# A change to a kernel

A Trainium2 kernel in Tile for eight cores. Each change is traced through the code before it is run; then its result is given, and at the end why.

## The inputs

From the reference program:

~~~python
D_MODEL = 1024
BATCH = 1
SEQ = 512
DEPTH = 1
CTX_LEN = 256
GRID_W = 64
CONV_DIM = D_MODEL
CONV_K = 31
SSM_EXPAND = 2
SSM_INNER = SSM_EXPAND * D_MODEL
SSM_HEAD_DIM = 64
SSM_HEADS = SSM_INNER // SSM_HEAD_DIM
SSM_GROUPS = 8
SSM_HPG = SSM_HEADS // SSM_GROUPS
SSM_STATE = 128
SSM_CONV_K = 5
SSM_CHUNK = 128
SSM_GN = SSM_GROUPS * SSM_STATE
XBC_DIM = SSM_INNER + 2 * SSM_GN
D_FF = 4 * D_MODEL
N_BRANCH = 2
COL_XBC = 0
COL_DT = COL_XBC + XBC_DIM
COL_Z = COL_DT + 2 * SSM_HEADS
COL_GLU = COL_Z + SSM_INNER
COL_GATE = COL_GLU + 2 * CONV_DIM
PROJ_DIM = COL_GATE + N_BRANCH * D_MODEL
EPS = 1e-6
kernel_name = "hybrid_conformer_ssd_prefix_dit_block"
F32 = jnp.float32
_first_inputs = setup_float32
_narrow_inputs = setup_float32
~~~

The reference program's inputs, by name, type and shape, before any split over the cores:

~~~text
x: bfloat16 [1, 512, 1024]
c: bfloat16 [1, 1024]
ctx: bfloat16 [1, 256, 1024]
c_ctx: bfloat16 [1024]
w_ada: bfloat16 [1, 1024, 6144]
b_ada: bfloat16 [1, 6144]
norm1_w: bfloat16 [1, 1024]
norm2_w: bfloat16 [1, 1024]
w_in: bfloat16 [1, 1024, 10304]
conv_dw_w: bfloat16 [1, 31, 1024]
conv_dw_b: bfloat16 [1, 1024]
conv_ln_w: bfloat16 [1, 1024]
conv_ln_b: bfloat16 [1, 1024]
w_conv_out: bfloat16 [1, 1024, 1024]
b_conv_out: bfloat16 [1, 1024]
ssm_conv_w: bfloat16 [1, 5, 4096]
ssm_conv_b: bfloat16 [1, 4096]
ssm_dt_bias: bfloat16 [1, 2, 32]
ssm_a_log: bfloat16 [1, 2, 32]
ssm_d: bfloat16 [1, 32]
ssm_norm_w: bfloat16 [1, 2048]
w_ssm_out: bfloat16 [1, 2048, 1024]
w_o: bfloat16 [1, 1024, 1024]
w_mlp1: bfloat16 [1, 1024, 4096]
w_mlp2: bfloat16 [1, 4096, 1024]
final_norm_w: bfloat16 [1024]
~~~

## The kernel

This version passes the check below. Parts that the changes do not touch are left out, as marked.

~~~python
from concourse import mybir, bass
AF = mybir.ActivationFunctionType
ALU = mybir.AluOpType
BF = mybir.dt.bfloat16
F32 = mybir.dt.float32
AX8 = ("core_a", "core_b", "hbm")
GRP = [list(range(8))]
EPS = 1e-6
RSQ = AF.Abs_reciprocal_sqrt
NPE = 9
DG31 = [(0, 3), (3, 2), (5, 4)]
SPL = [0, 640, 608, 544, 640, 640]
NEG = -1.0e30
COL_DT, COL_Z, COL_GLU, COL_GATE = 4096, 4160, 6208, 8256
def input_shard_spec():
    return {
        "w_conv_out": (None, None, AX8),
        "w_ssm_out": (None, None, AX8),
        "w_o": (None, None, AX8),
        "w_mlp1": (None, None, AX8),
        "w_mlp2": (None, AX8, None),
        "conv_dw_w": (None, None, AX8),
# ... lines 23 to 31 left out
def kernel(tc, ins, outs):
    ET = mybir.EngineType
    with tc.manual_schedule(engines={ET.PE, ET.Activation, ET.DVE, ET.SP}):
        body(tc, ins, outs)
def body(tc, ins, outs):
    nc = tc.nc
    V, S, G, T, Q = nc.vector, nc.scalar, nc.gpsimd, nc.tensor, nc.sync
    out = outs[0]
    nstream = [0]
    def coll(dst, src, dst_sync=None, **pat):
        nstream[0] += 1
        red = "reduce" in pat
        dsync = dst if dst_sync is None else dst_sync
        with tc.collective(replica_groups=GRP, shared_outs=[dsync], shared_ins=[src] if red else [],
                           sems=1, stream="s%d" % nstream[0]) as cc:
            (recv,) = cc.sems
            n = cc.remote_dma_broadcast_einops(dst, src, remote_sem=recv, **pat)
            cc.wait_inc(recv, n, acquire=[dsync], acquire_for_writing=[src] if red else [])
    with tc.sbuf_pool(name="sb", bufs=1) as sb, tc.psum_pool(name="ps", bufs=8) as pp:
        share = {"xpad": "g2b", "xn0": "uT", "xn1": "t1", "xn2": "uT", "xn3": "t1", "XR": "xsb", "XL": "wGb", "XC": "wGa", "acc": "wada1", "yall0": "xsb", "yall1": "wbig", "x1a0": "hT", "x1a1": "wxs", "oall0": "dg31", "oall1": "xp",
                 "mall0": "wada2", "sacc": "yz", "saccb": "un", "saccg": "offs", "mall1": "wada1", "part0": "wz", "part1": "xw", "fin0": "Lsum", "fin1": "Mt", "fin2": "wada2", "fin3": "wada1", "oall2": "xsb", "oall3": "wbig", "hid0": "dg5", "hid1": "wB"}
        def st(shape, dt, name):
            return sb.tile(shape, dt, name=name, tag=share.get(name, name))
        def pst():
            return pp.tile([128, 512], F32, name="ps", tag="ps")
        def pst_bf():
            return pp.tile([128, 1024], BF, name="psb", tag="ps")
# ... lines 59 to 68 left out
        S.activation(out=tbl[:, 3:4], in_=epst[0:1, :], func=AF.Tanh)
# ... lines 70 to 83 left out
        def win(tile, off, n):
            Q.dma_start(out=tile[:], in_=ins["w_in"][0, :, bass.ds(pid * n + off, n)].rearrange("(k p) c -> p k c", p=128))
# ... lines 86 to 106 left out
        def warm(n):
            pw = pst()
            for i in range(n):
                T.matmul(pw[:], lhsT=zz[:, 0:128], rhs=zz[:], start=True, stop=True)
        warm(6)
        pA = pst_bf()
        T.transpose(pA[:, 0:16], vecA[:], ident[0:16, 0:16])
        vA = st([128, 26], F32, "vA")
        V.tensor_copy(out=vA[:, 0:16], in_=pA[:, 0:16])
        csil = st([128, 8, 2], BF, "csil")
        tc2 = st([128, 16], F32, "tc2")
        S.activation(out=tc2[:], in_=vA[:, 0:16], func=AF.Tanh, scale=0.5)
        S.activation(out=tbl[:, 0:1], in_=epst[0:1, :], func=RSQ)
        V.scalar_tensor_tensor(out=csil[:].rearrange("p k n -> p n k"), in0=tc2[:].rearrange("p (n k) -> p n k", n=2), scalar=1.0, in1=vA[:, 0:16].rearrange("p (n k) -> p n k", n=2), op0=ALU.add, op1=ALU.mult)
        warm(6)
        ssx = st([128, 2, 6], F32, "ssx")
        rx = st([128, 6], F32, "rx")
        junk = st([128, 768], BF, "junk")
        junk2 = st([128, 512], BF, "junk2")
        hT = st([128, 8, 768], BF, "hT")
        def sq_tile(t):
            n = SPL[t]
            if n == 0:
                V.scalar_tensor_tensor(out=hT[:, 0:2, 0:512], in0=xsb[:, t, :].rearrange("p (a b) -> p a b", a=2), scalar=1.0 / 1024, in1=xsb[:, t, :].rearrange("p (a b) -> p a b", a=2), op0=ALU.mult, op1=ALU.mult, accum_out=ssx[:, 1, t:t + 1])
                S.activation(out=rx[:, t:t + 1], in_=ssx[:, 1, t:t + 1], func=RSQ, bias=epst[:])
                return
            S.activation(out=junk[:, 0:n], in_=xsb[:, t, 0:n], func=AF.Square, scale=1.0 / 32, accum_out=ssx[:, 0, t:t + 1])
            V.scalar_tensor_tensor(out=junk2[:, 0:1024 - n], in0=xsb[:, t, n:1024], scalar=1.0 / 1024, in1=xsb[:, t, n:1024], op0=ALU.mult, op1=ALU.mult, accum_out=ssx[:, 1, t:t + 1])
        def rx_tiles(a, b):
            V.scalar_tensor_tensor(out=rx[:, a:b], in0=ssx[:, 0, a:b], scalar=EPS, in1=ssx[:, 1, a:b], op0=ALU.add, op1=ALU.add)
            S.activation(out=rx[:, a:b], in_=rx[:, a:b], func=RSQ)
        def diag_tile(t):
            V.tensor_scalar(out=xsb[:, t, :], in0=xsb[:, t, :], scalar1=rx[:, t:t + 1], scalar2=None, op0=ALU.mult)
        s1 = st([128, 8, 2], F32, "s1")
        def hT_mm(ps, tiles, j0):
            for j, t in enumerate(tiles):
                for kt in range(8):
                    T.transpose(ps[kt][:, (j0 + j) * 128:(j0 + j + 1) * 128], xsb[:, t, kt * 128:(kt + 1) * 128], ident[:])
        def hT_evac(ps, lo, w, n):
            for kt in range(8):
                p = ps[kt]
                if kt in (0, 2, 4, 5, 7):
                    V.tensor_scalar(out=hT[:, kt, lo:lo + w], in0=p[:, 0:w], scalar1=s1[:, kt, n:n + 1], scalar2=modA[:, kt, n:n + 1], op0=ALU.mult, op1=ALU.add)
                else:
                    S.activation(out=hT[:, kt, lo:lo + w], in_=p[:, 0:w], func=AF.Identity, scale=s1[:, kt, n:n + 1], bias=modA[:, kt, n:n + 1])
        sq_tile(0)
        sq_tile(1)
        diag_tile(0)
        T.transpose(pA[:, 16:18], vecA2[:], ident[0:2, 0:2])
        V.tensor_copy(out=vA[:, 16:18], in_=pA[:, 16:18])
# ... lines 157 to 164 left out
        V.scalar_tensor_tensor(out=modo[:], in0=pm[:, 0:4].rearrange("p (b n) -> p b n", b=2), scalar=0.5, in1=vA[:, 16:18].unsqueeze(2).to_broadcast([128, 2, 2]), op0=ALU.mult, op1=ALU.add)
        modA = st([128, 16, 2], F32, "modA")
        T.transpose(pA[:, 18:26], vecA3[:], ident[0:8, 0:8])
        V.tensor_copy(out=vA[:, 18:26], in_=pA[:, 18:26])
        coll(modA[:].rearrange("p (r b) n -> p r (b n)", r=8), modo[:].rearrange("p b n -> p (b n)"), repeat="R p f -> S p R f")
        wGa = st([128, 8, 128], BF, "wGa")
        wB = st([128, 8, 128], BF, "wB")
# ... lines 172 to 206 left out
        Q.dma_start(out=w2[:], in_=ins["w_mlp2"][0].rearrange("(k p) c -> p k c", p=128))
        wso = st([128, 16, 128], BF, "wso")
        Q.dma_start(out=wso[:], in_=ins["w_ssm_out"][0].rearrange("(k p) c -> p k c", p=128))
        w1 = st([128, 8, 512], BF, "w1")
        Q.dma_start(out=w1[:], in_=ins["w_mlp1"][0].rearrange("(k p) c -> p k c", p=128))
# ... lines 212 to 225 left out
        V.scalar_tensor_tensor(out=s1[:], in0=modA[:, 8:16, :], scalar=1.0, in1=vA[:, 18:26].unsqueeze(2).to_broadcast([128, 8, 2]), op0=ALU.add, op1=ALU.mult)
        ps = [pst_bf() for kt in range(8)]
        def keep(n):
            for i in range(n):
                T.transpose(ps[7][:, 512:640], zz[:, 0:128], ident[:])
# ... lines 231 to 236 left out
        S.activation(out=tbl[:, 1:2], in_=epst[0:1, :], func=AF.Tanh)
# ... lines 238 to 268 left out
        def inproj(i, ctx):
            p = pst()
            n, lo, dst = (256, 512, 518) if ctx else (512, 0, 2)
            for kt in range(8):
                T.matmul(p[:, 0:n], lhsT=wt[i](kt), rhs=hT[:, kt, lo:lo + n], start=(kt == 0), stop=(kt == 7))
            if True:
                S.activation(out=xp[:, i, dst:dst + n], in_=p[:, 0:n], func=AF.Copy)
            else:
                V.tensor_copy(out=xp[:, i, dst:dst + n], in_=p[:, 0:n])
        def hT_ctx(kts):
            for kt in kts:
                p = pst_bf()
                for j in range(2):
                    T.transpose(p[:, j * 128:(j + 1) * 128], xsb[:, 4 + j, kt * 128:(kt + 1) * 128], ident[:])
                if kt in (1, 3, 5, 7):
                    V.tensor_scalar(out=hT[:, kt, 512:768], in0=p[:, 0:256], scalar1=s1[:, kt, 1:2], scalar2=modA[:, kt, 1:2], op0=ALU.mult, op1=ALU.add)
                else:
                    S.activation(out=hT[:, kt, 512:768], in_=p[:, 0:256], func=AF.Identity, scale=s1[:, kt, 1:2], bias=modA[:, kt, 1:2])
# ... lines 287 to 292 left out
        V.tensor_copy(out=vC[:], in_=pC[:, 0:32])
        vCh = st([128, 31], F32, "vCh")
        V.tensor_scalar(out=vCh[:], in0=vC[:, 0:31], scalar1=0.5, scalar2=None, op0=ALU.mult)
        vCb = st([128, 31], BF, "vCb")
        V.tensor_copy(out=vCb[:], in_=vCh[:])
        dg31 = st([128, NPE, 128], BF, "dg31")
        def build31(lo, n):
            G.tensor_tensor(out=dg31[:, lo:lo + n, :], in0=ident[:].unsqueeze(1).to_broadcast([128, n, 128]), in1=vCb[:, lo:lo + n].unsqueeze(2).to_broadcast([128, n, 128]), op=ALU.mult)
        for lo, n in DG31[:2]:
            build31(lo, n)
        cB = st([128, 2, 4, 128], BF, "cB")
        V.tensor_copy(out=cB[0:64], in_=sel[0:64].unsqueeze(1).unsqueeze(3).to_broadcast([64, 2, 4, 128]))
        V.tensor_copy(out=cB[64:128], in_=mB[64:128].unsqueeze(2).to_broadcast([64, 2, 4, 128]))
        XL = st([128, 4, 2, 128], BF, "XL")
        V.tensor_copy(out=XL[:].rearrange("p c d q -> p c (d q)"), in_=mA[:].rearrange("p d q -> p (d q)").unsqueeze(1).to_broadcast([128, 4, 256]))
        tg = st([128, 512], BF, "tg")
        S.activation(out=tg[:], in_=pb[:], func=AF.Tanh, scale=0.5)
        for t in (4, 5):
            sq_tile(t)
        V.scalar_tensor_tensor(out=rx[:, 4:6], in0=ssx[:, 0, 4:6], scalar=EPS, in1=ssx[:, 1, 4:6], op0=ALU.add, op1=ALU.add)
# ... lines 313 to 317 left out
        V.scalar_tensor_tensor(out=up[:, :, 15:79], in0=tg[:].rearrange("p (s t) -> p s t", s=8), scalar=1.0, in1=pa[:].rearrange("p (s t) -> p s t", s=8), op0=ALU.add, op1=ALU.mult)
        for t in (4, 5):
            diag_tile(t)
        inproj(2, False)
        pB = pst_bf()
        T.transpose(pB[:, 0:20], vecB[0:20, :], ident[0:20, 0:20])
        vB = st([128, 48], F32, "vB")
        vBb = st([128, 20], BF, "vBb")
        V.tensor_copy(out=vBb[:], in_=pB[:, 0:20])
        dg5 = st([128, 20, 128], BF, "dg5")
        for lo in (10, 15, 0, 5):
            G.tensor_tensor(out=dg5[:, lo:lo + 5, :], in0=ident[:].unsqueeze(1).to_broadcast([128, 5, 128]), in1=vBb[:, lo:lo + 5].unsqueeze(2).to_broadcast([128, 5, 128]), op=ALU.mult)
        id16 = st([128, 16], BF, "id16")
        selS = st([128, 4, 16, 4], BF, "selS")
# ... lines 332 to 339 left out
        acc = st([128, 2, 512], F32, "acc")
        def taps(lo, hi):
            for j in range(lo, hi):
                a = acc[:, (j - NPE) % 2].rearrange("p (s t) -> p s t", s=8)
                if j == NPE:
                    V.tensor_scalar(out=a, in0=up[:, :, j:j + 64], scalar1=vCh[:, j:j + 1], scalar2=vC[:, 31:32], op0=ALU.mult, op1=ALU.add)
                elif j == NPE + 1:
                    V.tensor_scalar(out=a, in0=up[:, :, j:j + 64], scalar1=vCh[:, j:j + 1], scalar2=None, op0=ALU.mult)
                else:
                    V.scalar_tensor_tensor(out=a, in0=up[:, :, j:j + 64], scalar=vCh[:, j:j + 1], in1=a, op0=ALU.mult, op1=ALU.add)
        S.activation(out=tbl[:, 2:3], in_=epst[0:1, :], func=AF.Softplus)
        taps(NPE, NPE + 2)
        inproj(0, False)
        hT_ctx(range(8))
        XR = st([128, 4, 2, 4, 128], BF, "XR")
        for c in range(4):
            (S.copy if c < 1 else G.tensor_copy)(out=XR[:, c].rearrange("p d h q -> p (d h q)"), in_=cB[:].rearrange("p d h q -> p (d h q)"))
        inproj(1, False)
        taps(NPE + 2, NPE + 6)
        pdt = pst()
# ... lines 360 to 363 left out
        V.tensor_tensor(out=dtb[:], in0=pdt[:, 0:48].rearrange("p (t i) -> p t i", t=6), in1=smallb[:, 1, :].unsqueeze(1).to_broadcast([128, 6, 8]), op=ALU.add)
        dt = st([128, 6, 8], F32, "dt")
        S.activation(out=dt[:], in_=dtb[:], func=AF.Softplus)
        dtc = st([128, 4, 8], F32, "dtc")
        dta = st([128, 6, 8], F32, "dta")
        V.scalar_tensor_tensor(out=dta[:], in0=dt[:], scalar=-1.0, in1=aexp[:].unsqueeze(1).to_broadcast([128, 6, 8]), op0=ALU.mult, op1=ALU.mult)
        V.tensor_scalar(out=dtc[:], in0=dt[:, 0:4, :], scalar1=1e-30, scalar2=None, op0=ALU.max)
        lnd = st([128, 4, 8], F32, "lnd")
        S.activation(out=lnd[:], in_=dtc[:], func=AF.Ln)
        inproj(3, False)
        pB = pst_bf()
        T.transpose(pB[:, 0:48], vecB[0:48, :], ident[0:48, 0:48])
        inproj(2, True)
        taps(NPE + 6, NPE + 10)
        V.tensor_copy(out=vB[:], in_=pB[:, 0:48])
        pc = pst()
        cum6 = pc[:, 0:48].rearrange("p (t i) -> p t i", i=8)
        tot6 = pc[:, 48:96].rearrange("p (t i) -> p t i", i=8)
        T.matmul(cum6[:, :, 0:4], lhsT=tri[:, 0, :], rhs=dta[:, :, 0:4], start=True, stop=True)
        T.matmul(cum6[:, :, 4:8], lhsT=tri[:, 1, :], rhs=dta[:, :, 4:8], start=True, stop=True)
        T.matmul(tot6, lhsT=tri[:, 2, :], rhs=dta[:], start=True, stop=True)
        E = st([128, 112], F32, "E")
        cums = st([128, 12, 8], F32, "cums")
        V.tensor_copy(out=cums[:].rearrange("p t i -> p (t i)"), in_=pc[:, 0:96])
        ex = st([128, 6, 8], F32, "ex")
        V.tensor_tensor(out=ex[:], in0=cums[:, 6:12], in1=cums[:, 0:6], op=ALU.subtract)
        V.tensor_tensor(out=ex[:, 4, 0:4], in0=ex[:, 4, 0:4], in1=cums[:, 11, 0:4], op=ALU.add)
        V.tensor_tensor(out=ex[:, 5, 4:8], in0=ex[:, 5, 4:8], in1=cums[:, 10, 4:8], op=ALU.add)
        S.activation(out=E[:, 0:64].rearrange("p (u t i) -> p u t i", u=2, i=8), in_=pc[:, 0:96].rearrange("p (u t i) -> p u t i", u=2, i=8)[:, :, 0:4], func=AF.Exp)
        S.activation(out=E[:, 64:112], in_=ex[:].rearrange("p t i -> p (t i)"), func=AF.Exp)
# ... lines 394 to 396 left out
        V.tensor_copy(out=cv5[:, 0], in_=cum4)
        V.tensor_tensor(out=cv5[:, 1], in0=lnd[:].rearrange("p t (d h) -> p t d h", d=2), in1=cum4, op=ALU.subtract)
        r1 = st([128, 8, 2, 4], F32, "r1")
        V.tensor_copy(out=parts[:, :, :, 0:4], in_=cv[:])
        V.tensor_tensor(out=r1[:], in0=cv[:], in1=parts[:, :, :, 0:4], op=ALU.subtract)
        V.tensor_copy(out=parts[:, :, :, 4:8], in_=r1[:])
        V.tensor_tensor(out=parts[:, :, :, 8:12], in0=r1[:], in1=parts[:, :, :, 4:8], op=ALU.subtract)
        wgt = st([128, 6, 8], BF, "wgt")
        V.tensor_tensor(out=wgt[:], in0=E[:, 64:112].rearrange("p (t i) -> p t i", i=8), in1=dt[:], op=ALU.mult)
        inproj(0, True)
        inproj(1, True)
        pT = [pst_bf(), pst_bf()]
        for cd in range(8):
            T.transpose(pT[cd // 4][0:64, (cd % 4) * 128:(cd % 4 + 1) * 128], parts[:, cd].rearrange("p y a -> p (y a)"), ident[:])
        XC = st([32, 8, 128], BF, "XC")
# ... lines 412 to 415 left out
        for c in range(4):
            for d in range(2):
                (G if c > 1 and d == 1 else V).tensor_tensor(out=XR[0:32, c, d], in0=XC[:, 2 * c + d, :].unsqueeze(1).to_broadcast([32, 4, 128]), in1=cB[0:32, d], op=ALU.mult)
        taps(NPE + 10, NPE + 14)
        Lsum = st([128, 4, 4, 128], BF, "Lsum")
        def segs(c):
            Lt = []
            for d in range(2):
                pS = pst()
                T.matmul(pS[:], lhsT=XL[:, c, d, :], rhs=XR[:, c, d].rearrange("p h q -> p (h q)"), start=True, stop=True)
                L = sb.tile([128, 4, 128], BF, name="L", tag="L%d" % d, bufs=2)
                S.activation(out=L[:].rearrange("p h q -> p (h q)"), in_=pS[:], func=AF.Exp)
                Lt.append(L)
            G.tensor_tensor(out=Lsum[:, c], in0=Lt[0][:], in1=Lt[1][:], op=ALU.add)
# ... lines 430 to 441 left out
        V.tensor_tensor(out=acc[:, 0], in0=pu[:], in1=acc[:, 0], op=ALU.add)
        V.tensor_tensor(out=uc[:], in0=acc[:, 0], in1=acc[:, 1], op=ALU.add)
# ... lines 444 to 452 left out
        BT = st([128, 768], BF, "BT")
        CT = st([128, 512], BF, "CT")
# ... lines 455 to 457 left out
        S.activation(out=BT[:, 0:512], in_=p[:], func=AF.Silu, bias=vB[:, 20:21])
# ... lines 459 to 461 left out
        S.activation(out=BT[:, 512:768], in_=p[:, 0:256], func=AF.Silu, bias=vB[:, 20:21])
# ... lines 463 to 465 left out
        S.activation(out=CT[:], in_=p[:], func=AF.Silu, bias=vB[:, 21:22])
        xtok = st([128, 6, 256], BF, "xtok")
        def xsconv(pr):
            p = pst()
            T.matmul(p[:].rearrange("p (t c) -> p t c", t=2), lhsT=ones[0:1, :], rhs=xsb_row[:].unsqueeze(1).to_broadcast([1, 2, 256]), start=True, stop=False)
            for tt in range(2):
                t = pr * 2 + tt
                off = t * 128 if t < 4 else 516 + (t - 4) * 128
                for i in range(2):
                    o = p[:, tt * 256 + i * 128:tt * 256 + (i + 1) * 128]
                    for j in range(5):
                        T.matmul(o, lhsT=xp[:, i, off + j:off + j + 128], rhs=dg5[:, 5 * i + j, :], start=False, stop=(tt == 1 and i == 1 and j == 4))
            S.activation(out=xtok[:, pr * 2:pr * 2 + 2, :].rearrange("p t c -> p (t c)"), in_=p[:], func=AF.Silu)
        gts = [st([128, 512], BF, "g%d" % i) for i in range(2)]
        pgs = {}
        def gate_mm(k, lo, n, a, b):
            if a == 0:
                pgs[k, lo] = pst()
            for kt in range(a, b):
                T.matmul(pgs[k, lo][:, 0:n], lhsT=(wgs, wgc)[k][:, kt, :], rhs=hT[:, kt, lo:lo + n], start=(kt == 0), stop=(kt == 7))
        def gate(k, lo, n, a=0):
            if a or (k, lo) not in pgs:
                gate_mm(k, lo, n, a, 8)
            p = pgs[k, lo]
            g = gts[k][:, lo:lo + n]
            S.activation(out=g, in_=p[:, 0:n], func=AF.Tanh, scale=0.5)
            V.tensor_scalar(out=g, in0=g, scalar1=0.5, scalar2=0.5, op0=ALU.mult, op1=ALU.add)
# ... lines 493 to 495 left out
        def xweight(eng, t, d):
            eng.tensor_tensor(out=xw[:, t, d], in0=xtok[:, t, :].rearrange("p (h e) -> p h e", h=4),
                              in1=wgt[:, t, 4 * d:4 * d + 4].unsqueeze(2).to_broadcast([128, 4, 64]), op=ALU.mult)
# ... lines 499 to 505 left out
        for t in range(4):
            T.matmul(pcb[:, t * 128:(t + 1) * 128], lhsT=BT[:, t * 128:(t + 1) * 128], rhs=CT[:, t * 128:(t + 1) * 128], start=True, stop=True)
        cbT = st([128, 4, 128], BF, "cbT")
        S.activation(out=cbT[:].rearrange("p t q -> p (t q)"), in_=pcb[:], func=AF.Copy)
        Btok = st([128, 6, 128], BF, "Btok")
        pt = pst_bf()
        for t in range(6):
            T.transpose(pt[:, t * 128:(t + 1) * 128], BT[:, t * 128:(t + 1) * 128], ident[:])
        S.activation(out=Btok[:].rearrange("p t n -> p (t n)"), in_=pt[:, 0:768], func=AF.Copy)
        pt = pst_bf()
        for t in range(4):
            T.transpose(pt[:, t * 128:(t + 1) * 128], uc[:, t * 128:(t + 1) * 128], ident[:])
        ucv = st([128, 4, 128], BF, "ucv")
        S.activation(out=ucv[:].rearrange("p t c -> p (t c)"), in_=pt[:, 0:512], func=AF.Copy)
        Mt = st([128, 4, 4, 128], BF, "Mt")
        def decay_cb(t):
            V.tensor_tensor(out=Mt[:, t], in0=Lsum[:, t], in1=cbT[:, t, :].unsqueeze(1).to_broadcast([128, 4, 128]), op=ALU.mult)
# ... lines 523 to 527 left out
        bsta = st([128, 8, 24], F32, "bsta")
        coll(bsta[:], bst[:].rearrange("p t k -> p (t k)"), repeat="R p f -> S p R f")
        E2 = st([128, 3, 2, 4], F32, "E2")
        for i in range(3):
# ... lines 532 to 536 left out
        for t in (4, 5):
            T.matmul(pX[:], lhsT=Btok[:, t, :], rhs=xw[:, t].rearrange("p d h e -> p (d h e)"), start=(t == 4), stop=(t == 5))
        S.activation(out=Hst[:, 0].rearrange("p d c -> p (d c)"), in_=pX[:], func=AF.Copy)
        xweight(G, 1, 1)
        zs = st([128, 4, 256], BF, "zs")
        zp = {}
        def z_mm(t):
            if t % 2 == 0:
                zp[t // 2] = pst()
            tt = t % 2
            for kt in range(8):
                T.matmul(zp[t // 2][:, tt * 256:(tt + 1) * 256], lhsT=hT[:, kt, t * 128:(t + 1) * 128], rhs=wz[:, kt, :], start=(kt == 0), stop=(kt == 7))
        def z_act(pr):
            p = zp[pr]
            S.activation(out=zs[:, pr * 2:pr * 2 + 2, :].rearrange("p t c -> p (t c)"), in_=p[:], func=AF.Silu)
        pst_s = {}
        def state_mm(i):
            p = pst()
            pst_s[i] = p
            for d, t in ((0, i), (1, 3 - i)):
                T.matmul(p[:, d * 256:(d + 1) * 256], lhsT=Btok[:, t, :], rhs=xw[:, t, d].rearrange("p h e -> p (h e)"), start=True, stop=True)
        tmps = {}
        def state_mul(i):
            tmps[i] = sb.tile([128, 512], F32, name="stp", tag="stp", bufs=1)
            src = pX[:].rearrange("p (i e) -> p i e", i=8) if i == 0 else Hst[:, i].rearrange("p d (h e) -> p (d h) e", h=4)
            V.tensor_tensor(out=tmps[i][:].rearrange("p (i e) -> p i e", i=8), in0=src,
                            in1=E2[:, i].rearrange("p d h -> p (d h)").unsqueeze(2).to_broadcast([128, 8, 64]), op=ALU.mult)
        def state_add(i):
            V.tensor_tensor(out=Hst[:, i + 1].rearrange("p d c -> p (d c)"), in0=tmps[i][:], in1=pst_s[i][:], op=ALU.add)
        decay_cb(2)
        xweight(V, 3, 1)
        xweight(G, 2, 1)
        state_mul(0)
        z_mm(0)
        state_mm(0)
        z_mm(1)
        z_act(0)
        state_add(0)
        xweight(V, 2, 0)
        state_mm(1)
        state_mm(2)
        mv = st([128, 4, 2], F32, "mv")
        bview = bsta[:].rearrange("p r (t k) -> p t r k", t=4)
        for t in range(4):
            V.bn_aggr(out=mv[:, t, :], in_=bview[:, t])
        V.tensor_scalar(out=mv[:, :, 1], in0=mv[:, :, 1], scalar1=EPS, scalar2=None, op0=ALU.add)
        G.tensor_tensor(out=mv[:, :, 1], in0=mv[:, :, 1], in1=mhalf[:], op=ALU.pow)
        state_mul(1)
        decay_cb(3)
        state_add(1)
        nmr = st([128, 4], F32, "nmr")
        V.scalar_tensor_tensor(out=nmr[:], in0=mv[:, :, 0], scalar=-1.0, in1=mv[:, :, 1], op0=ALU.mult, op1=ALU.mult)
        un = st([128, 4, 128], BF, "un")
        for t in range(2):
            S.activation(out=un[:, t, :], in_=ucv[:, t, :], func=AF.Identity, scale=mv[:, t, 1:2], bias=nmr[:, t:t + 1])
        state_mul(2)
        vBn = st([128, 16], BF, "vBn")
        V.tensor_copy(out=vBn[:], in_=vB[:, 32:48])
        for k in range(4):
            G.tensor_tensor(out=wso[:, 4 * k:4 * k + 4, :], in0=wso[:, 4 * k:4 * k + 4, :], in1=vBn[:, 4 * k:4 * k + 4].unsqueeze(2).to_broadcast([128, 4, 128]), op=ALU.mult)
        state_add(2)
        z_mm(2)
        z_mm(3)
        ssy = st([128, 4], F32, "ssy")
        yT = [st([128, 516], BF, "yT%d" % i) for i in range(2)]
        yall = [st([128, 8, 516], BF, "yall%d" % i) for i in range(2)]
        offs = st([128, 4, 8, 64], BF, "offs")
        yz = st([128, 4, 256], BF, "yz")
        po, py = {}, {}
        def y_off(t):
            po[t] = pst()
            for d, i in ((0, t), (1, 3 - t)):
                T.matmul(po[t][:, d * 256:(d + 1) * 256], lhsT=CT[:, t * 128:(t + 1) * 128], rhs=Hst[:, i, d, :], start=True, stop=True)
            if t == 1:
                for i in range(8):
                    S.activation(out=offs[:, t, i, :], in_=po[t][:, i * 64:(i + 1) * 64], func=AF.Copy, scale=E[:, t * 8 + i:t * 8 + i + 1])
                return
            V.tensor_tensor(out=offs[:, t], in0=po[t][:].rearrange("p (i e) -> p i e", i=8), in1=E[:, t * 8:(t + 1) * 8].unsqueeze(2).to_broadcast([128, 8, 64]), op=ALU.mult)
        def y_diag(t):
            py[t] = pst()
            for h in range(4):
                o = py[t][:, h * 64:(h + 1) * 64]
                T.matmul(o, lhsT=dgD[:, h, :], rhs=xtok[:, t, h * 64:(h + 1) * 64], start=(h == 0), stop=False)
                T.matmul(o, lhsT=Mt[:, t, h, :], rhs=xtok[:, t, h * 64:(h + 1) * 64], start=False, stop=False)
        def y_sum(t):
            for d in range(2):
                T.matmul(py[t][:, 0:256], lhsT=ident[:], rhs=offs[:, t, 4 * d:4 * d + 4, :].rearrange("p h e -> p (h e)"), start=False, stop=(d == 1))
            V.tensor_tensor(out=yz[:, t, :], in0=py[t][:, 0:256], in1=zs[:, t, :], op=ALU.mult)
        def y_sq(t):
            S.activation(out=junk[:, 0:256], in_=yz[:, t, :], func=AF.Square, accum_out=ssy[:, t:t + 1])
        def y_out(t):
            pt = pst_bf()
            for i in range(2):
                T.transpose(pt[:, i * 128:(i + 1) * 128], yz[:, t, i * 128:(i + 1) * 128], ident[:])
            hf, lo = t // 2, (t % 2) * 128
            S.activation(out=yT[hf][:, 0:512].rearrange("p (i c) -> p i c", i=2)[:, :, lo:lo + 128], in_=pt[:, 0:256].rearrange("p (i c) -> p i c", i=2), func=AF.Copy)
            if t in (0, 3):
                sl = ssy[:, 2 * hf:2 * hf + 2]
                V.tensor_copy(out=yT[hf][:, 512:514], in_=sl)
                V.tensor_tensor(out=yT[hf][:, 514:516], in0=sl, in1=yT[hf][:, 512:514], op=ALU.subtract)
                coll(yall[hf][:], yT[hf][:], repeat="R p f -> S p R f")
        y_off(1)
        y_off(2)
        y_diag(1)
        pt = pst_bf()
        for t in range(2):
            T.transpose(pt[:, t * 128:(t + 1) * 128], un[:, t, :], ident[:])
        uT = st([128, 512], BF, "uT")
        ptu = pt
        uall = st([128, 8, 512], BF, "uall")
        def u_send(hf):
            tok = slice(hf * 256, (hf + 1) * 256)
            S.activation(out=uT[:, tok], in_=ptu[:, tok], func=AF.Silu, scale=vB[:, 22:23], bias=vB[:, 23:24])
            coll(uall[:, :, tok], uT[:, tok], repeat="R p f -> S p R f")
        u_send(0)
        z_act(1)
        y_diag(0)
        y_off(0)
        y_diag(2)
        gate_mm(0, 0, 256, 0, 4)
        y_sum(1)
        y_sum(0)
        y_diag(3)
        y_off(3)
        for t in range(2, 4):
            V.tensor_scalar(out=un[:, t, :], in0=ucv[:, t, :], scalar1=mv[:, t, 0:1], scalar2=mv[:, t, 1:2], op0=ALU.subtract, op1=ALU.mult)
        y_sq(1)
        y_out(1)
        gate_mm(0, 0, 256, 4, 8)
        y_sq(0)
        y_out(0)
        y_sum(2)
        gate_mm(1, 0, 256, 0, 4)
        y_sum(3)
        gate_mm(1, 0, 256, 4, 8)
        for t in range(2, 4):
            T.transpose(ptu[:, t * 128:(t + 1) * 128], un[:, t, :], ident[:])
        y_sq(2)
        y_sq(3)
        y_out(2)
        y_out(3)
        u_send(1)
        pm2 = pst()
        for k in range(4):
            for kt in range(8):
                T.matmul(pm2[:, k:k + 1], lhsT=wada2[:, kt, k, :], rhs=csil[:, kt, 0:1], start=(kt == 0), stop=(kt == 7))
        pxc = pst_bf()
        for t in range(4):
            T.transpose(pxc[:, t * 128:(t + 1) * 128], xcol[:, t, :], ident[:])
        gate(0, 0, 256)
        gate(1, 0, 256)
        modB = st([128, 4], F32, "modB")
        V.scalar_tensor_tensor(out=modB[:], in0=pm2[:, 0:4], scalar=0.5, in1=vB[:, 28:32], op0=ALU.mult, op1=ALU.add)
        modBa = st([128, 8, 4], F32, "modBa")
        coll(modBa[:], modB[:], repeat="R p f -> S p R f")
        s2 = st([128, 1], F32, "s2")
        V.scalar_tensor_tensor(out=s2[:], in0=modB[:, 2:3], scalar=1.0, in1=vB[:, 27:28], op0=ALU.add, op1=ALU.mult)
        gs2 = st([128, 1], F32, "gs2")
        V.tensor_tensor(out=gs2[:], in0=modB[:, 0:1], in1=s2[:], op=ALU.mult)
        xTo = st([128, 512], BF, "xTo")
        V.tensor_copy(out=xTo[:], in_=pxc[:, 0:512])
        xTs = st([128, 512], BF, "xTs")
        V.tensor_scalar(out=xTs[:], in0=pxc[:, 0:512], scalar1=s2[:], scalar2=None, op0=ALU.mult)
        t1 = st([128, 512], BF, "t1")
        def conv_out(hf):
            lo = hf * 256
            p = pst()
            for kt in range(8):
                T.matmul(p[:, 0:256], lhsT=wco[:, kt, :], rhs=uall[:, kt, lo:lo + 256], start=(kt == 0), stop=(kt == 7))
            return p
        def conv_gate(hf, p):
            tok = slice(hf * 256, (hf + 1) * 256)
            V.scalar_tensor_tensor(out=t1[:, tok], in0=p[:, 0:256], scalar=vB[:, 24:25], in1=gts[1][:, tok], op0=ALU.add, op1=ALU.mult)
        x1tt = st([128, 4, 128], BF, "x1tt")
        sst = st([128, 4], F32, "sst")
        x1a = [st([128, 8, 256], BF, "x1a%d" % i) for i in range(2)]
        mall = [st([128, 8, 256], BF, "mall%d" % i) for i in range(2)]
        sqa = [st([128, 8, 2], F32, "sqa%d" % i) for i in range(2)]
        hid = [st([128, 4, 256], BF, "hid%d" % i) for i in range(2)]
        part = [st([128, 2, 1024], BF, "part%d" % i) for i in range(2)]
        fin = [st([128, 1024], BF, "fin%d" % i) for i in range(4)]
        xpad = st([128, 1024], BF, "xpad")
        oall = [st([64, 8, 256], BF, "oall%d" % i) for i in range(4)]
        ov = out[0].rearrange("(h j s a) (b c) -> h j (a b) s c", h=2, j=2, s=8, c=256)
        r2s = {}
        def hold(*dsts):
            for d in dsts:
                V.memset(d, 0.0)
        tbl2 = st([1, 3], F32, "tbl2")
        def table(i, func):
            S.activation(out=tbl2[:, i - 2:i - 1], in_=epst[0:1, :], func=func)
        table(2, RSQ)
        def merge(hf, pt1, mid=None):
            tok = slice(hf * 256, (hf + 1) * 256)
            ya = yall[hf]
            ry = st([128, 2], F32, "ry%d" % hf)
            V.tensor_reduce(out=ry[:], in_=ya[:, :, 512:516].rearrange("p r (i t) -> p t r i", i=2), axis=mybir.AxisListType.XY, op=ALU.add)
            if hf == 1:
                shift_w1(0)
                shift_w1(1)
            S.activation(out=ry[:], in_=ry[:], func=RSQ, scale=1.0 / 2048, bias=epst[:])
            if hf == 0:
                table(3, AF.Tanh)
            if hf == 0:
                conv_gate(hf, pt1)
            ryp = st([128, 2, 2], BF, "ryp%d" % hf)
            V.tensor_copy(out=ryp[:, 0, :], in_=ry[:])
            V.tensor_tensor(out=ryp[:, 1, :], in0=ry[:], in1=ryp[:, 0, :], op=ALU.subtract)
            p = pst()
            prb = pst()
            for kk in range(16):
                if hf == 1 and kk == 4:
                    conv_gate(1, conv_out(1))
                if kk == 6 and mid is not None:
                    mid()
                if kk == 13:
                    for t in range(2):
                        for i in range(2):
                            T.matmul(prb[:, t * 128:(t + 1) * 128], lhsT=ryp[:, i, t:t + 1].to_broadcast([128, 128]), rhs=ident[:], start=(i == 0), stop=(i == 1))
                r, i = kk // 2, kk % 2
                T.matmul(p[:, 0:256], lhsT=wso[:, kk, :], rhs=ya[:, r, i * 256:(i + 1) * 256], start=(kk == 0), stop=(kk == 15))
            gsr = st([128, 256], F32, "gsr%d" % hf)
            V.tensor_tensor(out=gsr[:], in0=prb[:, 0:256], in1=gts[0][:, tok], op=ALU.mult)
            mT = st([128, 256], BF, "mT%d" % hf)
            V.tensor_tensor(out=mT[:], in0=p[:, 0:256], in1=gsr[:], op=ALU.mult)
            V.tensor_tensor(out=mT[:], in0=mT[:], in1=t1[:, tok], op=ALU.add)
            coll(mall[hf][:], mT[:], repeat="R p f -> S p R f")
        def w_out(hf):
            tok = slice(hf * 256, (hf + 1) * 256)
            p = pst()
            for kt in range(8):
                T.matmul(p[:, 0:256], lhsT=wo[:, kt, :], rhs=mall[hf][:, kt, :], start=(kt == 0), stop=(kt == 7))
            x1s = st([128, 256], BF, "x1s%d" % hf)
            V.scalar_tensor_tensor(out=x1s[:], in0=p[:, 0:256], scalar=gs2[:], in1=xTs[:, tok], op0=ALU.mult, op1=ALU.add)
            x1 = st([128, 256], BF, "x1%d" % hf)
            V.scalar_tensor_tensor(out=x1[:], in0=p[:, 0:256], scalar=modB[:, 0:1], in1=xTo[:, tok], op0=ALU.mult, op1=ALU.add)
            coll(x1a[hf][:], x1s[:], repeat="R p f -> S p R f")
            return x1
        def x1_rows(hf, x1):
            pt = pst_bf()
            for t in range(2):
                T.transpose(pt[:, t * 128:(t + 1) * 128], x1[:, t * 128:(t + 1) * 128], ident[:])
            for t in range(2):
                S.activation(out=junk[:, 0:128], in_=pt[:, t * 128:(t + 1) * 128], func=AF.Square, accum_out=sst[:, 2 * hf + t:2 * hf + t + 1])
            V.tensor_copy(out=x1tt[:, 2 * hf:2 * hf + 2, :].rearrange("p t c -> p (t c)"), in_=pt[:, 0:256])
            coll(sqa[hf][:], sst[:, 2 * hf:2 * hf + 2], repeat="R p f -> S p R f")
        pml = {}
        def mlp1(hf, pr, mid=None, at=(1, 0)):
            p = pst()
            pml[hf, pr] = p
            for m in range(2):
                mt = 2 * pr + m
                for kt in range(8):
                    if mid is not None and (m, kt) == at:
                        mid()
                    T.matmul(p[:, m * 256:(m + 1) * 256], lhsT=w1[:, kt, mt * 128:(mt + 1) * 128], rhs=x1a[hf][:, kt, :], start=(kt == 0 and m == 0), stop=(kt == 7 and m == 1))
        rinvs = {}
        rits = {}
        def rows_a(hf):
            ms = st([128, 2], F32, "ms%d" % hf)
            V.reduce_sum(out=ms[:], in_=sqa[hf][:].rearrange("p r t -> p t r"), axis=mybir.AxisListType.X)
            V.tensor_scalar(out=ms[:], in0=ms[:], scalar1=1.0 / 1024, scalar2=EPS, op0=ALU.mult, op1=ALU.add)
            r2 = st([128, 2], F32, "r2%d" % hf)
            V.reciprocal(out=r2[:], in_=ms[:])
            r2s[hf] = r2
            rs = st([128, 2], F32, "rs%d" % hf)
            S.activation(out=rs[:], in_=ms[:], func=RSQ)
            rit = st([128, 2], BF, "rit%d" % hf)
            V.tensor_tensor(out=rit[:], in0=ms[:], in1=rs[:], op=ALU.mult)
            rits[hf] = rit
        def rows_b(hf):
            rit = rits[hf]
            p = pst()
            for t in range(2):
                T.matmul(p[:, t * 128:(t + 1) * 128], lhsT=rit[:, t:t + 1].to_broadcast([128, 128]), rhs=ident[:], start=True, stop=True)
            rinvb = st([128, 256], BF, "rinvb%d" % hf)
            S.activation(out=rinvb[:], in_=p[:, 0:256], func=AF.Copy)
            rinvs[hf] = rinvb
        def relu2(hf):
            for pr in range(2):
                p = pml[hf, pr]
                o = hid[hf][:, 2 * pr:2 * pr + 2, :].rearrange("p m t -> p (m t)")
                rl = sb.tile([128, 512], BF, name="rl", tag="rl", bufs=2)
                for m in range(2):
                    mt = 2 * pr + m
                    V.scalar_tensor_tensor(out=rl[:, m * 256:(m + 1) * 256], in0=rinvs[hf][:], scalar=csc[:, mt:mt + 1], in1=p[:, m * 256:(m + 1) * 256], op0=ALU.mult, op1=ALU.add)
                if pr == 0:
                    S.activation(out=rl[:], in_=rl[:], func=AF.Relu)
                    S.activation(out=o, in_=rl[:], func=AF.Square)
                else:
                    V.scalar_tensor_tensor(out=o, in0=rl[:], scalar=0.0, in1=rl[:], op0=ALU.max, op1=ALU.mult)
        def mlp2(hf, t):
            r2 = r2s[hf]
            last = hf == 1 and t == 1
            for i, (lo, n) in enumerate([(0, 512), (512, 256), (768, 256)] if last else [(0, 512), (512, 512)]):
                p = pst()
                for mt in range(4):
                    T.matmul(p[:, 0:n], lhsT=hid[hf][:, mt, t * 128:(t + 1) * 128], rhs=w2g[:, mt, lo:lo + n], start=(mt == 0), stop=(mt == 3))
                    if last and i == 0 and mt == 1:
                        final_sq(0)
                        final_norm(0)
                o = part[hf][:, t, lo:lo + n]
                if last:
                    V.scalar_tensor_tensor(out=o, in0=p[:, 0:n], scalar=r2[:, t:t + 1], in1=xpad[:, lo:lo + n], op0=ALU.mult, op1=ALU.add)
                elif i == 0:
                    S.activation(out=o, in_=p[:, 0:n], func=AF.Copy, scale=r2[:, t:t + 1])
                else:
                    V.tensor_scalar(out=o, in0=p[:, 0:n], scalar1=r2[:, t:t + 1], scalar2=None, op0=ALU.mult)
                if last:
                    h = slice(lo, lo + n)
                    coll(fin[3][:, h], part[hf][:, t, h], rearrange="R (S a) c -> S (R a) c")
            if not last:
                own = part[hf][:, t, bass.ds(pidv * 128, 128)]
                V.tensor_tensor(out=own, in0=own, in1=x1tt[:, 2 * hf + t, :], op=ALU.add)
            if not last:
                coll(fin[2 * hf + t][:], part[hf][:, t, :], rearrange="R (S a) c -> S (R a) c")
        x2s, ss2s = {}, {}
        xns = {}
        def final_sum(g):
            x2s[g] = pst()
            x2 = x2s[g]
            for b in range(4):
                T.matmul(x2[0:64, 0:256], lhsT=selS[:, b].rearrange("p a b -> p (a b)"), rhs=fin[g][:, b * 256:(b + 1) * 256], start=(b == 0), stop=(b == 3))
        def final_sq(g):
            x2 = x2s[g]
            ss2 = st([64, 1], F32, "ss2%d" % g)
            ss2s[g] = ss2
            S.activation(out=junk[0:64, 0:256], in_=x2[0:64, 0:256], func=AF.Square, scale=1.0 / 32, accum_out=ss2[:])
            xns[g] = st([64, 256], F32, "xn%d" % g)
            V.tensor_tensor(out=xns[g][:], in0=x2[0:64, 0:256], in1=finw[0:64, :], op=ALU.mult)
        def final_norm(g):
            hf, t = g // 2, g % 2
            p = pst()
            T.matmul(p[0:64, 0:1], lhsT=blk4[0:64].rearrange("p a b -> p (a b)")[:, 0:64], rhs=ss2s[g][:], start=True, stop=True)
            rf = st([64, 1], F32, "rf%d" % g)
            S.activation(out=rf[:], in_=p[0:64, 0:1], func=RSQ, bias=epst[0:64, :])
            xo = st([64, 256], BF, "xo%d" % g)
            V.tensor_scalar(out=xo[:], in0=xns[g][:], scalar1=rf[:], scalar2=None, op0=ALU.mult)
            coll(oall[g][:], xo[:], repeat="R p f -> S p R f")
            Q.dma_start(out=ov[hf, t], in_=oall[g][:])
        pt1 = conv_out(0)
        gate_mm(0, 256, 256, 0, 5)
        merge(0, pt1)
        gate(0, 256, 256, 5)
        hold(sqa[0][0:1, 0, 0:1], x1a[1][0:1, 0, 0:1])
        gate(1, 256, 256)
        table(4, RSQ)
        modBb = st([128, 2, 8], BF, "modBb")
        V.tensor_copy(out=modBb[:, 1, :], in_=modBa[:, :, 3])
        csc = st([128, 4], F32, "csc")
        sacc = st([128, 512], F32, "sacc")
        saccb = st([128, 512], BF, "saccb")
        saccg = st([128, 2, 512], BF, "saccg")
        onesc = st([128, 1], BF, "onesc")
        V.memset(onesc[:], 1.0)
        def shift_w1(kt):
            sc = modBa[:, kt, 1:2]
            if kt == 0:
                V.tensor_scalar(out=sacc[:], in0=w1[:, 0, :], scalar1=sc, scalar2=None, op0=ALU.mult)
            else:
                o = saccb if kt == 5 else sacc
                V.scalar_tensor_tensor(out=o[:], in0=w1[:, kt, :], scalar=sc, in1=sacc[:], op0=ALU.mult, op1=ALU.add)
        def shift_sum():
            pcs = pst()
            for mt in range(4):
                T.matmul(pcs[:, mt:mt + 1], lhsT=saccb[:, mt * 128:(mt + 1) * 128], rhs=onesc[:], start=True, stop=False)
                for j in range(2):
                    T.matmul(pcs[:, mt:mt + 1], lhsT=saccg[:, j, mt * 128:(mt + 1) * 128], rhs=onesc[:], start=False, stop=(j == 1))
            V.tensor_copy(out=csc[:], in_=pcs[:, 0:4])
        for j in range(2):
            G.tensor_scalar(out=saccg[:, j], in0=w1[:, 6 + j, :], scalar1=modBa[:, 6 + j, 1:2], scalar2=None, op0=ALU.mult)
        x1_ = {}
        merge(1, None, lambda: x1_.update({0: w_out(0)}))
        hold(sqa[1][0:1, 0, 0:1], fin[0][0:1, 0:1], fin[1][0:1, 0:1])
        g2b = st([128, 1024], BF, "g2b")
        def gate2(nh):
            pg = pst()
            for kt in range(4):
                T.matmul(pg[:, kt * 128:(kt + 1) * 128], lhsT=modBb[:, 1, nh * 4 + kt:nh * 4 + kt + 1].to_broadcast([128, 128]), rhs=ident[:], start=True, stop=True)
            S.activation(out=g2b[:, nh * 512:(nh + 1) * 512], in_=pg[:], func=AF.Copy)
        gate2(0)
        gate2(1)
        shift_w1(2)
        shift_w1(3)
        shift_w1(4)
        pf = pst()
        T.matmul(pf[:, 0:256], lhsT=sel4[:].rearrange("p a b -> p (a b)"), rhs=finr[:], start=True, stop=True)
        finw = st([128, 256], BF, "finw")
        S.activation(out=finw[:], in_=pf[:, 0:256], func=AF.Copy)
        x1_rows(0, x1_[0])
        shift_w1(5)
        w2g = st([128, 4, 1024], BF, "w2g")
        mlp1(0, 0, lambda: x1_.update({1: w_out(1)}), (1, 6))
        mlp1(0, 1, lambda: (rows_a(0), shift_sum(), x1_rows(1, x1_[1])))
        rows_b(0)
        for mt in range(4):
            eng = V if mt < 2 else G
            eng.tensor_tensor(out=w2g[:, mt, :], in0=w2[:, mt, :], in1=g2b[:], op=ALU.mult)
        mlp1(1, 0)
        rows_a(1)
        relu2(0)
        mlp1(1, 1)
        rows_b(1)
        relu2(1)
        G.memset(xpad[:], 0.0)
        mlp2(0, 0)
        mlp2(0, 1)
        V.tensor_copy(out=xpad[:, bass.ds(pidv * 128, 128)], in_=x1tt[:, 3, :])
        mlp2(1, 0)
        final_sum(0)
        mlp2(1, 1)
        final_sum(1)
        final_sq(1)
        final_sum(2)
        final_norm(1)
        final_sq(2)
        final_sum(3)
        final_norm(2)
        final_sq(3)
        final_norm(3)
~~~

## The check

Each version is built for the chip and then run in the instruction-level simulator with its race detector on. The run must end, and the outputs must be finite and agree with the reference within bounds. A version can fail by a data race, a semaphore race, a deadlock, NaN or inf, wrong values, a read of memory that it has not written, or a refusal by the build. The simulator fills memory that was never written with NaN and refuses most reads of bytes that still belong to an earlier tile. Tile gives a tile its slot at its first write; tiles of one tag take their slots in the order in which the code first writes them, while other ready work may be reordered; a deadlock over slots is found when the kernel is built.

## Change 1, to the kernel above

~~~diff
--- before.py
+++ after.py
@@ -597,7 +597,6 @@
         state_add(2)
         z_mm(2)
         z_mm(3)
-        ssy = st([128, 4], F32, "ssy")
         yT = [st([128, 516], BF, "yT%d" % i) for i in range(2)]
         yall = [st([128, 8, 516], BF, "yall%d" % i) for i in range(2)]
         offs = st([128, 4, 8, 64], BF, "offs")
@@ -623,18 +622,17 @@
                 T.matmul(py[t][:, 0:256], lhsT=ident[:], rhs=offs[:, t, 4 * d:4 * d + 4, :].rearrange("p h e -> p (h e)"), start=False, stop=(d == 1))
             V.tensor_tensor(out=yz[:, t, :], in0=py[t][:, 0:256], in1=zs[:, t, :], op=ALU.mult)
         def y_sq(t):
-            S.activation(out=junk[:, 0:256], in_=yz[:, t, :], func=AF.Square, accum_out=ssy[:, t:t + 1])
+            S.activation(out=junk[:, 0:256], in_=yz[:, t, :], func=AF.Square, accum_out=yT[t // 2][:, (t % 2) * 258 + 256:(t % 2) * 258 + 258].bitcast(F32))
         def y_out(t):
             pt = pst_bf()
             for i in range(2):
                 T.transpose(pt[:, i * 128:(i + 1) * 128], yz[:, t, i * 128:(i + 1) * 128], ident[:])
-            hf, lo = t // 2, (t % 2) * 128
-            S.activation(out=yT[hf][:, 0:512].rearrange("p (i c) -> p i c", i=2)[:, :, lo:lo + 128], in_=pt[:, 0:256].rearrange("p (i c) -> p i c", i=2), func=AF.Copy)
-            if t in (0, 3):
-                sl = ssy[:, 2 * hf:2 * hf + 2]
-                V.tensor_copy(out=yT[hf][:, 512:514], in_=sl)
-                V.tensor_tensor(out=yT[hf][:, 514:516], in0=sl, in1=yT[hf][:, 512:514], op=ALU.subtract)
-                coll(yall[hf][:], yT[hf][:], repeat="R p f -> S p R f")
+            hf, lo = t // 2, (t % 2) * 258
+            S.activation(out=yT[hf][:, lo:lo + 256], in_=pt[:, 0:256], func=AF.Copy)
+            if hf == 0:
+                coll(yall[0][:, :, lo:lo + 258], yT[0][:, lo:lo + 258], repeat="R p f -> S p R f")
+            elif t == 3:
+                coll(yall[1][:], yT[1][:], repeat="R p f -> S p R f")
         y_off(1)
         y_off(2)
         y_diag(1)
@@ -693,10 +691,6 @@
         V.scalar_tensor_tensor(out=s2[:], in0=modB[:, 2:3], scalar=1.0, in1=vB[:, 27:28], op0=ALU.add, op1=ALU.mult)
         gs2 = st([128, 1], F32, "gs2")
         V.tensor_tensor(out=gs2[:], in0=modB[:, 0:1], in1=s2[:], op=ALU.mult)
-        xTo = st([128, 512], BF, "xTo")
-        V.tensor_copy(out=xTo[:], in_=pxc[:, 0:512])
-        xTs = st([128, 512], BF, "xTs")
-        V.tensor_scalar(out=xTs[:], in0=pxc[:, 0:512], scalar1=s2[:], scalar2=None, op0=ALU.mult)
         t1 = st([128, 512], BF, "t1")
         def conv_out(hf):
             lo = hf * 256
@@ -730,7 +724,7 @@
             tok = slice(hf * 256, (hf + 1) * 256)
             ya = yall[hf]
             ry = st([128, 2], F32, "ry%d" % hf)
-            V.tensor_reduce(out=ry[:], in_=ya[:, :, 512:516].rearrange("p r (i t) -> p t r i", i=2), axis=mybir.AxisListType.XY, op=ALU.add)
+            V.tensor_reduce(out=ry[:], in_=ya[:].bitcast(F32).rearrange("p r (t q) -> p t r q", t=2)[:, :, :, 128], axis=mybir.AxisListType.X, op=ALU.add)
             if hf == 1:
                 shift_w1(0)
                 shift_w1(1)
@@ -754,7 +748,7 @@
                         for i in range(2):
                             T.matmul(prb[:, t * 128:(t + 1) * 128], lhsT=ryp[:, i, t:t + 1].to_broadcast([128, 128]), rhs=ident[:], start=(i == 0), stop=(i == 1))
                 r, i = kk // 2, kk % 2
-                T.matmul(p[:, 0:256], lhsT=wso[:, kk, :], rhs=ya[:, r, i * 256:(i + 1) * 256], start=(kk == 0), stop=(kk == 15))
+                T.matmul(p[:, 0:256], lhsT=wso[:, kk, :], rhs=ya[:, r].rearrange("p (t q) -> p t q", t=2)[:, :, i * 128:(i + 1) * 128], start=(kk == 0), stop=(kk == 15))
             gsr = st([128, 256], F32, "gsr%d" % hf)
             V.tensor_tensor(out=gsr[:], in0=prb[:, 0:256], in1=gts[0][:, tok], op=ALU.mult)
             mT = st([128, 256], BF, "mT%d" % hf)
@@ -875,8 +869,12 @@
             coll(oall[g][:], xo[:], repeat="R p f -> S p R f")
             Q.dma_start(out=ov[hf, t], in_=oall[g][:])
         pt1 = conv_out(0)
+        merge(0, pt1)
+        xTo = st([128, 512], BF, "xTo")
+        V.tensor_copy(out=xTo[:], in_=pxc[:, 0:512])
+        xTs = st([128, 512], BF, "xTs")
+        V.tensor_scalar(out=xTs[:], in0=pxc[:, 0:512], scalar1=s2[:], scalar2=None, op0=ALU.mult)
         gate_mm(0, 256, 256, 0, 5)
-        merge(0, pt1)
         gate(0, 256, 256, 5)
         hold(sqa[0][0:1, 0, 0:1], x1a[1][0:1, 0, 0:1])
         gate(1, 256, 256)
@@ -896,13 +894,16 @@
             else:
                 o = saccb if kt == 5 else sacc
                 V.scalar_tensor_tensor(out=o[:], in0=w1[:, kt, :], scalar=sc, in1=sacc[:], op0=ALU.mult, op1=ALU.add)
+        pcs = []
+        def shift_sum_g():
+            pcs.append(pst())
+            for mt in range(4):
+                for j in range(2):
+                    T.matmul(pcs[0][:, mt:mt + 1], lhsT=saccg[:, j, mt * 128:(mt + 1) * 128], rhs=onesc[:], start=(mt == 0 and j == 0), stop=False)
         def shift_sum():
-            pcs = pst()
             for mt in range(4):
-                T.matmul(pcs[:, mt:mt + 1], lhsT=saccb[:, mt * 128:(mt + 1) * 128], rhs=onesc[:], start=True, stop=False)
-                for j in range(2):
-                    T.matmul(pcs[:, mt:mt + 1], lhsT=saccg[:, j, mt * 128:(mt + 1) * 128], rhs=onesc[:], start=False, stop=(j == 1))
-            V.tensor_copy(out=csc[:], in_=pcs[:, 0:4])
+                T.matmul(pcs[0][:, mt:mt + 1], lhsT=saccb[:, mt * 128:(mt + 1) * 128], rhs=onesc[:], start=False, stop=(mt == 3))
+            V.tensor_copy(out=csc[:], in_=pcs[0][:, 0:4])
         for j in range(2):
             G.tensor_scalar(out=saccg[:, j], in0=w1[:, 6 + j, :], scalar1=modBa[:, 6 + j, 1:2], scalar2=None, op0=ALU.mult)
         x1_ = {}
@@ -924,6 +925,7 @@
         finw = st([128, 256], BF, "finw")
         S.activation(out=finw[:], in_=pf[:, 0:256], func=AF.Copy)
         x1_rows(0, x1_[0])
+        shift_sum_g()
         shift_w1(5)
         w2g = st([128, 4, 1024], BF, "w2g")
         mlp1(0, 0, lambda: x1_.update({1: w_out(1)}), (1, 6))
@@ -948,8 +950,8 @@
         final_sum(1)
         final_sq(1)
         final_sum(2)
+        final_sq(2)
         final_norm(1)
-        final_sq(2)
         final_sum(3)
         final_norm(2)
         final_sq(3)
~~~

### Trace

1. The diff in order.
   - `ssy` goes. `y_sq` now writes its sum into `yT[t // 2]`, columns 256:258 or 514:516, viewed as F32.
   - `y_out` lays `yT` out as two blocks of 258 columns. Half 0 is sent in two collectives of 258 columns each, half 1 in one.
   - `xTo` and `xTs`, which read PSUM tile `pxc`, move behind `merge(0, pt1)`.
   - `ry` reduces an F32 view of `yall`; the `wso` matmul takes a `[128, 2, 128]` rhs.
   - `gate_mm(0, 256, 256, 0, 5)` moves behind `merge(0)`.
   - `shift_sum` is split. `shift_sum_g` opens one PSUM tile with the `saccg` products after `x1_rows(0)`; `shift_sum` adds `saccb` later.
   - `final_sq(2)` moves ahead of `final_norm(1)`.

2. Layout of `yT`. For t=0, `lo`=0: data fills columns 0..255 and the sum 256..257. For t=1, `lo`=258: data fills 258..513 and the sum 514..515. The total is 516, the tile's width. The sums start at bytes 512 and 1028, both multiples of 4, so the F32 view meets the element alignment that the Trainium skill's SBUF page requires. For t=2 and t=3 the same numbers hold in `yT[1]`.

3. Are all sent bytes written first? The issue order is `y_sq(1)`, `y_out(1)`, `y_sq(0)`, `y_out(0)`, then `y_sq(2)`, `y_sq(3)`, `y_out(2)`, `y_out(3)`. The collective of t=1 reads 258:516, written by `y_sq(1)` and `y_out(1)`. That of t=0 reads 0:258, likewise complete. Half 1 is sent whole at t=3, after all four writes. No column is left unwritten.

4. Can the ACT writes for t=0 race with the transfer of t=1? The writes touch bytes 0..515, and the transfer reads bytes 516..1031. They are disjoint. Destinations `yall[0][:, :, 258:516]` and `[:, :, 0:258]` are disjoint too, and each collective has its own `recv` semaphore and its own stream name from `nstream`. `u_send` already has this form, with `uall[:, :, tok]` from two collectives. One extra semaphore is a small growth.

5. Does the slot of `yall0` still come free? It has tag `xsb`, with `xsb` and `XR` before it. The last printed readers of `xsb` are the transposes in `hT_ctx`, and `XR` is read in `segs`, both before `y_out`. The first collective takes the slot and the second writes the same tile. No reader of the older tiles moves.

6. The reduction: `ya[:]` is `[128, 8, 516]` BF, so its F32 view is `[128, 8, 258]`. With t=2, q is 129, and index 128 picks F32 elements 128 and 257, that is, BF columns 256..257 and 514..515. These are the sums. The view is `[p, t, r]`; axis X sums over the 8 ranks and leaves `[128, 2]`, the shape of `ry`. The old form also summed the hi and lo parts over XY; a single F32 needs no such axis. Input and output are both F32, so no low-precision accumulation arises.

7. The matmul: `ya[:, r]` split into t=2, q=258, sliced `i*128:(i+1)*128`, gives tokens of t=0, then of t=1, for channel block i. `y_out` wrote transposed block i at `lo + i*128`, so the order matches `wso[:, 2r+i]`. The rhs has 2 × 128 = 256 elements in the free dimensions and the output `p[:, 0:256]` has 256. Is the rank mismatch refused? The moving operand is legal as step and count pairs, and the counts agree; no printed line requires equal ranks. A builder rule here cannot be settled from the code, so a small doubt is left.

8. `accum_out` on ACT goes to an SBUF F32 operand, as `ssy` was. The sum is written afresh in the old code, since `ssy` was never cleared, so the new location needs no clear. ACT keeps the writes in its own queue; Tile carries the dependence to the collective through the bytes of `yT`.

9. `pxc` held longer: does the PSUM ring of 8 block? First writes after `pxc` and before its last reader: the `conv_out(0)` tile, then merge's `p` and `prb`. With `pxc` that is four, and the gates' tiles of columns 0:256 are drained by `gate(0, 0, 256)` and `gate(1, 0, 256)` earlier. Under either a free pool or a strict rotation of 8, none of those three needs the slot of `pxc`. `xTo` and `xTs` are first read in `w_out(0)`, called inside `merge(1)`, after both writes. `s2` is computed earlier. `t1` and `gts` columns 0:256 exist before `merge(0)` needs them.

10. `gate_mm(0, 256, 256, 0, 5)` still precedes `gate(0, 256, 256, 5)`, which continues at kt=5 in the same tile. `merge(0)` reads only gate columns 0:256. No dependence is turned round.

11. `shift_sum_g`: the first matmul, mt=0 j=0, has `start=True`. The Trainium skill's PSUM page says this clears the written bits of the whole 2 KiB bank on the quadrants written; M is 128, so all four. mt=0 j=1 adds. mt=1 j=0 finds clear bits and overwrites, j=1 adds; mt=3 likewise. `shift_sum` then adds `saccb` in columns 0..3 with `start=False`. Each column gets three products, as before. No second start reaches the bank while the tile is live. The older code restarted per mt, after finishing each column.

12. Readiness: `saccg` is written by GpSimd before `merge(1)`, `onesc` by a memset before that; `shift_sum_g` comes later. `saccb` is written by `shift_w1(5)`, issued after `shift_sum_g` but before `shift_sum`. `pcs` is filled before `pcs[0]` is used.

13. Slots with `pcs` open: after it come `mlp1(0, 0)`, `w_out(1)` and `mlp1(0, 1)`, then `shift_sum` frees it before `x1_rows(1)` opens its tile. Does anything before `shift_sum` need the slot of `pcs`? Three later tiles do not exhaust eight, and `pf`, the gate2 tiles and the tile of `x1_rows(0)` are drained by copies that do not depend on `pcs`.

14. The tail: `final_sq(2)` needs `x2s[2]`, made by `final_sum(2)` just before. It writes `xn2`, tag `uT`, shared with `xn0`. `xn0` is last read in `final_norm(0)`, issued inside `mlp2(1, 1)`, earlier on DVE, so the slot can be released. `xn3` shares `t1` with `xn1`; `final_norm(1)` still precedes `final_sq(3)`. `final_norm(1)` now waits behind the arrival of `fin[2]` on ACT and DVE, but `fin[2]` was sent in `mlp2(1, 0)` and needs nothing from `final_norm(1)`. No cycle.

15. Weighing. The riskiest new access is the strided F32 read of sums carried inside the BF collective. It closes on `(t % 2) * 258 + 256` matching q=129, index 128, with every sent column written first. The open-group PSUM tile closes on `start=(mt == 0 and j == 0)`. What remains is the unequal rank in the `wso` matmul, which the code does not decide. The forecast is that the version passes.

Verdict before the run: it passes the check (chance of passing: 84 in 100).

### Result

The version produced NaN or inf.

~~~text
concourse.bass_interp.WorkerFailure: Worker process crashed during simulation: 3 (exit code 1), 5 (exit code 1), 6 (exit code 1), 7 (exit code 1)
Worker 3 raised bass_rust.NonfiniteError: yT0_1042 has 1 nan elements, 0.0030281007751937986%
(The other workers' errors are in this exception's `raised`, and on stderr.)
~~~

## Trying a fix

Worker 3 reports 1 NaN in `yT0_1042`. 0.0030281 % is one in 33024, and 33024 = 128 × 258: the BF slice that one half-0 collective sends. Which of its two sends is not printed, nor are the messages of workers 5, 6 and 7. `y_sq` writes a raw F32 sum through `.bitcast(F32)` into BF columns 256:258 of the block. Its upper half is a finite BF value, but its lower half is arbitrary mantissa bits; with bits 7 to 14 all one and a nonzero remainder it reads as a BF NaN. Step 6 decoded only the F32 view. `y_sq`'s `accum_out` line set it off, and half 1 has the same slip. This repair sends finite BF numbers. Sending `yT` as F32 would hide a NaN in every other data element, so the high and low parts are restored inside each 258-column block.

~~~diff
--- before.py
+++ after.py
@@ -598,4 +598,5 @@
         z_mm(2)
         z_mm(3)
+        ssy = st([128, 4], F32, "ssy")
         yT = [st([128, 516], BF, "yT%d" % i) for i in range(2)]
         yall = [st([128, 8, 516], BF, "yall%d" % i) for i in range(2)]
@@ -623,5 +624,5 @@
             V.tensor_tensor(out=yz[:, t, :], in0=py[t][:, 0:256], in1=zs[:, t, :], op=ALU.mult)
         def y_sq(t):
-            S.activation(out=junk[:, 0:256], in_=yz[:, t, :], func=AF.Square, accum_out=yT[t // 2][:, (t % 2) * 258 + 256:(t % 2) * 258 + 258].bitcast(F32))
+            S.activation(out=junk[:, 0:256], in_=yz[:, t, :], func=AF.Square, accum_out=ssy[:, t:t + 1])
         def y_out(t):
             pt = pst_bf()
@@ -630,4 +631,6 @@
             hf, lo = t // 2, (t % 2) * 258
             S.activation(out=yT[hf][:, lo:lo + 256], in_=pt[:, 0:256], func=AF.Copy)
+            V.tensor_copy(out=yT[hf][:, lo + 256:lo + 257], in_=ssy[:, t:t + 1])
+            V.tensor_tensor(out=yT[hf][:, lo + 257:lo + 258], in0=ssy[:, t:t + 1], in1=yT[hf][:, lo + 256:lo + 257], op=ALU.subtract)
             if hf == 0:
                 coll(yall[0][:, :, lo:lo + 258], yT[0][:, lo:lo + 258], repeat="R p f -> S p R f")
@@ -725,5 +728,5 @@
             ya = yall[hf]
             ry = st([128, 2], F32, "ry%d" % hf)
-            V.tensor_reduce(out=ry[:], in_=ya[:].bitcast(F32).rearrange("p r (t q) -> p t r q", t=2)[:, :, :, 128], axis=mybir.AxisListType.X, op=ALU.add)
+            V.tensor_reduce(out=ry[:], in_=ya[:].rearrange("p r (t q) -> p t r q", t=2)[:, :, :, 256:258], axis=mybir.AxisListType.XY, op=ALU.add)
             if hf == 1:
                 shift_w1(0)
~~~

Each block still has 258 columns, now 256 data values and two finite BF parts of its sum, all written before its send. The reduction over ranks and parts yields `[128, 2]` as in the passing kernel. `ssy` takes back its 16 bytes per partition. The DVE copies wait only for `y_sq(t)`, issued earlier, so no cycle arises. What remains is a later fault that the first stop hid, in the moved `pxc` reads, the open PSUM group or the tail; passing is likelier. Chance of passing: 86 in 100.

The patched version passed the check.

The run confirms that finite BF parts in each block pass; the patched version was not run on a chip. The patch cures the fault in both halves. It gives up the unsplit F32 sum and `ACT`'s direct write into `yT`: DVE copies and subtracts once per `t`. "The DVE copies wait only for `y_sq(t)`" is false: DVE also runs its earlier work first, such as the multiply in `y_sum(0)`. No run tested the half-1 part alone.

## Why change 1 failed

The check fails a version by NaN or inf and does not limit this to the outputs, so every element that these collectives send must be a finite number in the type under which it is sent. Before the change, `V.tensor_copy` rounded the sum to BF and `V.tensor_tensor` stored the remainder as BF, so both parts were real BF numbers.

On a chip only the checker objects: the collective copies bytes, `ry` reads the sums as F32, and the `wso` matmul skips those columns.

The trace in hindsight. What step 2 states is true, but it stopped short. It set down "the F32 view meets the element alignment" and closed there; step 3 then asked only whether "all sent bytes" were written. Neither asked what those bytes mean under the type in `st([128, 516], BF, "yT%d" % i)`. It was assumed that a bit pattern carried in a BF tile is harmless as long as the reduction into `ry` views it as F32, though the collective reads it as BF. Asking which bit patterns the low half of an F32 sum can take, and reading them as BF, would have shown otherwise.

Step 15 named the read of the sums carried inside the BF collective as riskiest, but closed it on index arithmetic and left the send of those sums as BF unexamined. Its remaining doubt from step 7, the unequal rank of the `wso` operand, was empty: the failing version was built with that operand, and the patched version keeps it and passes. The F32 reduction of step 6 was replaced by the patch. The closures on the moved `pxc` reads, the open PSUM group and the tail stand as far as the patched version shows.

To carry over. When a change packs F32 values into a BF tile by `bitcast`, read each 16-bit half as BF wherever an instruction or a DMA reads it through a BF view, such as a send without the `bitcast`, since this simulator looks for NaN and inf in operands that are read, such as the source of a send, in the dtype of the view, and not only in outputs.
